# Two-layer transformer trunk: differential and indexed sparse attention, squared-ReLU MLPs

A Trainium2 kernel in Tile, and a series of changes to it. Each change is traced through the code, then its result is given.

`unit` streams each weight block from HBM into `raw`, ScalarE rounds it to the F32R tile `hi`, and VectorE keeps the remainder in `lo`. `mm3` then forms a product as three TensorE matmuls (high by high, high by low, low by high) accumulated in one PSUM tile. The eight PSUM banks are shared by two tags of four slots each: `acc` for the long projections and `wk` for transposes, attention scores and most MLP hidden blocks. Attention work is written as generators: `spawn` runs one up to its first non-zero pause, and each `tick` inside `mm3` counts pauses down, so that small matmuls are issued between those of a projection. Semaphores come from the recorded reads and writes of each tile, and a tile's slot is freed when all its accesses are done.

## The inputs

The reference program's inputs, by name, type and shape:

~~~text
x: float32 [1, 256, 1024]
positions: int32 [1, 256]
norm_mix: float32 [2, 1024]
norm_mlp: float32 [2, 1024]
mlp_w1: float32 [2, 1024, 4096]
mlp_w2: float32 [2, 4096, 1024]
diff_w_in: float32 [1, 1024, 3072]
diff_q_norm: float32 [1, 64]
diff_k_norm: float32 [1, 64]
diff_lam_q1: float32 [1, 64]
diff_lam_k1: float32 [1, 64]
diff_lam_q2: float32 [1, 64]
diff_lam_k2: float32 [1, 64]
diff_subln: float32 [1, 128]
diff_w_out: float32 [1, 1024, 1024]
dsa_w_in: float32 [1, 1024, 2376]
dsa_cq_norm: float32 [1, 256]
dsa_w_uq: float32 [1, 256, 1024]
dsa_w_uq_idx: float32 [1, 256, 512]
dsa_q_norm: float32 [1, 64]
dsa_k_norm: float32 [1, 64]
dsa_w_out: float32 [1, 1024, 1024]
~~~

## The kernel

This version passes the check below.

~~~python
import math
from contextlib import ExitStack
import numpy as np
import concourse.bass as bass
import concourse.tile as tile
from concourse import mybir
from concourse._compat import with_exitstack
F32 = mybir.dt.float32
F32R = mybir.dt.float32r
I32 = mybir.dt.int32
AF = mybir.ActivationFunctionType
OP = mybir.AluOpType
AX = mybir.AxisListType
D = 1024
S = 256
FF = 4096
EPS = 1e-6
BIG = 1.0e30
LAM_INIT = 0.8 - 0.6 * math.exp(-0.3 * 0)
RND = 12582912.0
C_NORM = 0
C_GT = 32
C_SUB = 36
C_CQ = 37
C_ROPE = 40
C_INV = 120
C_ID = 128
C_LAM = 256
C_END = 512
INV_FREQ = [1.0, 0.1939227432012558, 0.03760603070259094, 0.007292664609849453,
            0.0014142135623842478, 0.00027424818836152554, 5.3182957344688475e-05, 1.0313385246263351e-05]
PAUSE = {"idx scores 1": 1, "idx transposes 0": 1, "idx transposes 1": 36, "q1 transposes 0": 1,
         "out0": 1, "out1": 2, "out2": 24, "out3": 27}
@with_exitstack
def trunk(ctx: ExitStack, tc: tile.TileContext, x_in, pos_in, pack_in, wf, out):
    nc = tc.nc
    E = ctx.enter_context
    const = E(tc.tile_pool(name="const", bufs=1))
    wraw = E(tc.tile_pool(name="wraw", bufs=3))
    wsp = E(tc.tile_pool(name="wsp", bufs=4))
    act = E(tc.tile_pool(name="act", bufs=8))
    qkp = E(tc.tile_pool(name="qkp", bufs=8))
    sc = E(tc.tile_pool(name="sc", bufs=2))
    tiny = E(tc.tile_pool(name="tiny", bufs=4))
    psum = E(tc.tile_pool(name="psum", bufs=8, space=bass.MemoryType.PSUM))
    mm = nc.tensor.matmul
    def acc():
        return psum.tile([128, 512], F32, name="acc", bufs=4)
    def wk():
        return psum.tile([128, 512], F32, name="wk", bufs=4)
    x = [const.tile([128, D], F32, name=f"x{t}") for t in range(2)]
    pack = const.tile([128, C_END], F32, name="pack")
    posi = const.tile([128, 2], I32, name="posi")
    def load_x(t, n):
        nc.sync.dma_start(x[t][:, n * 512:(n + 1) * 512], x_in[t * 128:(t + 1) * 128, n * 512:(n + 1) * 512])
    nc.scalar.preload_act_table_set("trig_and_small")
    load_x(0, 0)
    nc.scalar.dma_start(pack[:, :C_LAM], pack_in[:, :C_LAM])
    nc.scalar.dma_start(posi, pos_in)
    ident = pack[:, C_ID:C_ID + 128]
    cmask = const.tile([128, 384], F32, name="cmask")
    vt = const.tile([128, 2, D], F32, name="vt")
    nc.vector.memset(vt[:, 0, :128], 0.0)
    nc.gpsimd.memset(cmask, 0.0)
    nc.gpsimd.memset(cmask[0:64, 64:128], BIG)
    nc.gpsimd.memset(cmask[0:64, 320:384], BIG)
    for _ in range(7):
        mm(wk()[:, :128], vt[:, 0, :128], vt[:, 0, :128], start=True, stop=True)
    def pause(stage):
        return PAUSE.get(stage, 0)
    side = []
    inside = [False]
    def advance(e, to_end=False):
        was, inside[0] = inside[0], True
        while e in side and (to_end or e[0] <= 0):
            try:
                e[0] = next(e[1])
            except StopIteration:
                side.remove(e)
        inside[0] = was
    def spawn(gen):
        e = [0, gen]
        side.append(e)
        advance(e)
        return e
    def need(*es):
        for e in es:
            advance(e, True)
    def tick():
        if not inside[0]:
            for e in list(side):
                e[0] -= 1
                advance(e)
    off = [0]
    def unit(cols=2048, dmas=1, pieces=1, between=None):
        raw = wraw.tile([128, 2048], F32, name="raw")
        hi = wsp.tile([128, 2048], F32R, name="whi")
        lo = wsp.tile([128, 2048], F32R, name="wlo")
        src = bass.AP(tensor=wf.tensor, offset=wf.offset + off[0], ap=[[cols, 128], [1, cols]])
        off[0] += 128 * cols
        step = cols // dmas
        for i in range(dmas):
            c = slice(i * step, (i + 1) * step)
            nc.sync.dma_start(raw[:, c], src[:, c])
            if between is not None and i == 0:
                between()
        step = cols // pieces
        for i in range(pieces):
            c = slice(i * step, (i + 1) * step)
            nc.scalar.activation(hi[:, c], raw[:, c], AF.Copy)
            nc.vector.tensor_tensor(lo[:, c], raw[:, c], hi[:, c].bitcast(F32), op=OP.subtract)
        return hi[:, :cols], lo[:, :cols]
    def mm3(ps, ah, al, wh, wl, first, last):
        mm(ps, ah, wh, start=first, stop=False)
        tick()
        mm(ps, ah, wl, start=False, stop=False)
        tick()
        mm(ps, al, wh, start=False, stop=last)
        tick()
    eps = const.tile([128, 1], F32, name="eps")
    nc.vector.memset(eps, EPS)
    tables = []
    def rsqrt(ss, parts, shape, scon=None):
        v = tiny.tile(shape, F32, name="rs_v")
        y = tiny.tile(shape, F32, name="rs_y")
        a = tiny.tile(shape, F32, name="rs_a")
        r = tiny.tile(shape, F32, name="rs_r", bufs=6)
        with tc.issue_after(tables[0]):
            for i, m in parts:
                nc.vector.tensor_scalar(v[i], ss[i], m, EPS, op0=OP.mult, op1=OP.add)
                nc.scalar.activation(y[i], ss[i], AF.Ln, bias=eps[:, 0:1], scale=m)
            nc.scalar.activation(y, y, AF.Exp, scale=-0.5)
        nc.vector.tensor_tensor(a, y, y, op=OP.mult)
        nc.vector.scalar_tensor_tensor(a, a, -0.5, v, op0=OP.mult, op1=OP.mult)
        if scon is not None:
            nc.vector.tensor_tensor(y, y, scon, op=OP.mult)
        nc.vector.scalar_tensor_tensor(r, a, 1.5, y, op0=OP.add, op1=OP.mult)
        return r
    def rsqrt_start(v, shape):
        y = tiny.tile(shape, F32, name="rs_y")
        a = tiny.tile(shape, F32, name="rs_a")
        nc.vector.tensor_scalar(y.bitcast(I32), v.bitcast(I32), -0.5, float(0x5f3759df),
                                op0=OP.mult, op1=OP.add)
        for _ in range(3):
            nc.vector.tensor_tensor(a, y, y, op=OP.mult)
            nc.vector.scalar_tensor_tensor(a, a, -0.5, v, op0=OP.mult, op1=OP.mult)
            nc.vector.scalar_tensor_tensor(y, a, 1.5, y, op0=OP.add, op1=OP.mult)
        return y
    def row_scale(need_s):
        ss = tiny.tile([128, 2], F32, name="rowss")
        for t in range(2):
            j = sc.tile([128, D], F32, name="qn")
            with tc.issue_after(behind[0]):
                nc.scalar.activation(j, x[t], AF.Square, accum_out=ss[:, t:t + 1])
        v = tiny.tile([128, 2], F32, name="rowv")
        nc.vector.tensor_scalar(v, ss, 1.0 / D, EPS, op0=OP.mult, op1=OP.add)
        s2 = tiny.tile([128, 2], F32, name="rows2")
        nc.vector.reciprocal(s2, v)
        s = None
        if need_s:
            s = const.tile([128, 2], F32, name=f"srow{need_s}")
            nc.vector.tensor_copy(s, rsqrt_start(v, [128, 2]))
        return s, s2
    def new_h():
        return [[act.tile([128, 4, 256], F32R, name="act") for _ in range(2)] for _ in range(2)]
    behind = []
    def make_h(h, gc, t, n, js=(0, 1)):
        hi, lo = h[n]
        for j in js:
            ps = wk()[:, :256]
            for i in range(2):
                c = n * 4 + j * 2 + i
                nc.tensor.transpose(ps[:, i * 128:(i + 1) * 128], x[t][:, c * 128:(c + 1) * 128], ident)
            ops = [((slice(None), j * 2 + i, slice(t * 128, t * 128 + 128)), ps[:, i * 128:(i + 1) * 128],
                    pack[:, gc + n * 4 + j * 2 + i:gc + n * 4 + j * 2 + i + 1]) for i in range(2)]
            for o, p, g in ops:
                behind[:] = [nc.scalar.activation(hi[o], p, AF.Copy, scale=g).ins]
            for o, p, g in ops:
                nc.vector.scalar_tensor_tensor(lo[o], p, g, hi[o].bitcast(F32), op0=OP.mult, op1=OP.subtract)
    def lhs(h, kt, t):
        hi, lo = h[kt // 4]
        c = slice(t * 128, t * 128 + 128)
        return hi[:, kt % 4, c], lo[:, kt % 4, c]
    def project(ps, h, parts, n):
        nk = sum(p[2] for p in parts)
        k0 = 0
        for wh, wl, cnt in parts:
            wh = wh.rearrange("p (k n) -> p k n", n=n)
            wl = wl.rearrange("p (k n) -> p k n", n=n)
            for t in range(2):
                for i in range(cnt):
                    k = k0 + i
                    ah, al = lhs(h, k, t)
                    mm3(ps[t], ah, al, wh[:, i], wl[:, i], k == 0, k == nk - 1)
            k0 += cnt
    def quad(us):
        return [(wh, wl, 4) for wh, wl in us]
    rc = const.tile([128, 2, 5, 16], F32, name="rc")
    rsn = const.tile([128, 2, 5, 16], F32, name="rsn")
    def rope_tables():
        ve = nc.gpsimd
        posf = const.tile([128, 2], F32, name="posf")
        ve.tensor_copy(posf, posi)
        shp = [128, 2, 8]
        ang = const.tile(shp, F32, name="ang")
        for t in range(2):
            ve.tensor_scalar(ang[:, t], pack[:, C_INV:C_INV + 8], posf[:, t:t + 1], None, op0=OP.mult)
        tp = const.tile(shp, F32, name="tp")
        n = const.tile(shp, F32, name="rn")
        nh = const.tile(shp, F32, name="rnh")
        def take(v, m, c):
            ve.tensor_scalar(tp, m, c, None, op0=OP.mult)
            ve.tensor_tensor(v, v, tp, op=OP.subtract)
        def whole(o, v, c):
            ve.tensor_scalar(o, v, c, RND, op0=OP.mult, op1=OP.add)
            ve.tensor_scalar(o, o, RND, None, op0=OP.subtract)
        two_pi = 2.0 * math.pi
        a2 = const.tile(shp, F32, name="a2")
        whole(a2, ang, 2.0 ** -24)
        take(ang, a2, 2.0 ** 24)
        c1 = math.floor(two_pi * 2 ** 9) / 2 ** 9
        c2 = math.floor((two_pi - c1) * 2 ** 21) / 2 ** 21
        whole(n, ang, 1.0 / two_pi)
        ve.tensor_scalar(nh, n, 1.0 / 2048, RND, op0=OP.mult, op1=OP.add)
        ve.tensor_scalar(nh, nh, RND, 2048.0, op0=OP.subtract, op1=OP.mult)
        nl = const.tile(shp, F32, name="rnl")
        ve.tensor_tensor(nl, n, nh, op=OP.subtract)
        for c in (c1, c2):
            take(ang, nh, c)
            take(ang, nl, c)
        take(ang, n, two_pi - c1 - c2)
        b1 = math.floor(two_pi * 2 ** 14) / 2 ** 14
        def wrap(v):
            whole(n, v, 1.0 / two_pi)
            take(v, n, b1)
            take(v, n, two_pi - b1)
        k24 = -0.8939688666801969
        kh = math.floor(k24 * 2 ** 12) / 2 ** 12
        b = const.tile(shp, F32, name="rb")
        ve.tensor_scalar(b, a2, kh, None, op0=OP.mult)
        wrap(b)
        ve.tensor_tensor(ang, ang, b, op=OP.add)
        take(ang, a2, kh - k24)
        wrap(ang)
        lim = 3.1415925
        ve.tensor_scalar(ang, ang, lim, -lim, op0=OP.min, op1=OP.max)
        sn = const.tile([128, 2, 16], F32, name="sn")
        cs = const.tile([128, 2, 16], F32, name="cs")
        hp = const.tile([128, 1], F32, name="hp")
        nc.gpsimd.memset(hp, math.pi / 2)
        nc.scalar.activation(sn[:, :, 0:8], ang, AF.Sin)
        nc.scalar.activation(b, ang, AF.Abs)
        last = nc.scalar.activation(cs[:, :, 0:8], b, AF.Sin, bias=hp[:, 0:1], scale=-1.0)
        with tc.issue_after(last.ins):
            tables.append(nc.scalar.preload_act_table_set("natural_log_exp_and_others").ins)
        ve.tensor_scalar(sn[:, :, 8:16], sn[:, :, 0:8], -1.0, None, op0=OP.mult)
        ve.tensor_copy(cs[:, :, 8:16], cs[:, :, 0:8])
        g = pack[:, C_ROPE:C_ROPE + 80].rearrange("p (a b) -> p a b", b=16)
        for t in range(2):
            ve.tensor_tensor(rc[:, t], g, cs[:, t][:, None, :].to_broadcast([128, 5, 16]), op=OP.mult)
            ve.tensor_tensor(rsn[:, t], g, sn[:, t][:, None, :].to_broadcast([128, 5, 16]), op=OP.mult)
    def rope(v, t, ty, ng, ns, eng):
        shape = [128, ng, ns, 16]
        xv = v.rearrange("p (g s) d -> p g s d", g=ng)
        t1 = sc.tile([128, 8, 16], F32, name="rp1")[:, :ng * ns].rearrange("p (g s) d -> p g s d", g=ng)
        t2 = sc.tile([128, 8, 16], F32, name="rp2")[:, :ng * ns].rearrange("p (g s) d -> p g s d", g=ng)
        if ng == 1:
            shape = [128, ns, 16]
            xv, t1, t2 = v, t1[:, 0], t2[:, 0]
            tabs = [r[:, t, ty][:, None, :].to_broadcast(shape) for r in (rc, rsn)]
            q = lambda a, lo, hi: a[:, :, lo:hi]
        else:
            tabs = [r[:, t, ty:ty + ng][:, :, None, :].to_broadcast(shape) for r in (rc, rsn)]
            q = lambda a, lo, hi: a[:, :, :, lo:hi]
        eng.tensor_tensor(t1, q(xv, 0, 16), tabs[0], op=OP.mult)
        eng.tensor_tensor(t2, q(xv, 0, 16), tabs[1], op=OP.mult)
        eng.tensor_tensor(q(xv, 0, 8), q(t1, 0, 8), q(t2, 8, 16), op=OP.add)
        eng.tensor_tensor(q(xv, 8, 16), q(t1, 8, 16), q(t2, 0, 8), op=OP.add)
    def qk_post(ps, m, scon, ty, ng, nq, gcols, nm):
        qn = sc.tile([128, 2, 512], F32, name="qn")
        ss = tiny.tile([128, 2, 8], F32, name="qkss")
        for t in range(2):
            nc.scalar.activation(qn[:, t], ps[t], AF.Copy)
            sq = sc.tile([128, 512], F32, name="sq")
            nc.scalar.activation(sq, qn[:, t], AF.Square)
            nc.vector.tensor_reduce(ss[:, t], sq.rearrange("p (h d) -> p h d", d=64), axis=AX.X, op=OP.add)
        every = slice(None)
        parts = [((every, t), m[:, t:t + 1]) for t in range(2)]
        rs = rsqrt(ss, parts, [128, 2, 8], scon)
        for t in range(2):
            o = qn[:, t].rearrange("p (h d) -> p h d", d=64)
            if nq < 8:
                nc.vector.tensor_tensor(o[:, nq:], o[:, nq:],
                                        rs[:, t, nq:][:, :, None].to_broadcast([128, 8 - nq, 64]), op=OP.mult)
            rope(o, t, ty, ng, 8 // ng, nc.vector)
        res = []
        for b in range(2):
            yield pause(f"{nm} transposes {b}")
            pt = wk()
            for i in range(2):
                for t in range(2):
                    c = b * 256 + i * 128
                    nc.tensor.transpose(pt[:, i * 256 + t * 128:i * 256 + t * 128 + 128],
                                        qn[:, t, c:c + 128], ident)
            o = qkp.tile([128, 2, 256], F32, name="qkT")
            nc.scalar.activation(o.rearrange("p a b -> p (a b)"), pt, AF.Copy,
                                 scale=pack[:, gcols[b]:gcols[b] + 1])
            res.append(o)
        return res + [rs]
    TS = (slice(0, 128), slice(128, 384))
    def dots(q, k):
        ps = [wk() for _ in range(2)]
        for t in range(2):
            for r in range(2):
                rows = slice(64 * r, 64 * r + 64)
                mm(ps[r][:, TS[t]], q[rows, t * 128:t * 128 + 128], k[rows, 0:128 * t + 128], start=True, stop=True)
        return ps
    def scores(qT, kT, i, mask):
        res = []
        for ps in dots(qT[:, i], kT[:, i]):
            s = sc.tile([128, 384], F32, name="s", bufs=6)
            mn = tiny.tile([128, 2], F32, name="mn", bufs=8)
            for t in range(2):
                nc.vector.tensor_tensor_reduce(s[:, TS[t]], ps[:, TS[t]], mask[:, TS[t]], 1.0, 3.0e38,
                                               op0=OP.add, op1=OP.min, accum_out=mn[:, t:t + 1])
            res.append((s, mn))
        return res
    def expo(s, mn, nsc, z):
        p = s
        nb = tiny.tile([128, 2], F32, name="nb", bufs=8)
        nc.vector.scalar_tensor_tensor(nb, mn, -1.0, nsc, op0=OP.mult, op1=OP.mult)
        for t in range(2):
            nc.scalar.activation(p[:, TS[t]], s[:, TS[t]], AF.Exp, bias=nb[:, t:t + 1], scale=nsc[:, t:t + 1],
                                 accum_out=z[t])
        return p
    def to_keys(p):
        pt = wk()
        for i in range(3):
            nc.tensor.transpose(pt[:, i * 128:(i + 1) * 128], p[:, i * 128:(i + 1) * 128], ident)
        o = sc.tile([128, 384], F32, name="aT", bufs=8)
        nc.scalar.activation(o, pt[:, :384], AF.Copy)
        return o
    def weighted(ps, c, w, aT, v, vc):
        mm(ps[:, c:c + w], aT[:, 0:128], v[:, 0, vc:vc + w], start=True, stop=True)
        mm(ps[:, c + w:c + 2 * w], aT[:, 128:256], v[:, 0, vc:vc + w], start=True, stop=False)
        mm(ps[:, c + w:c + 2 * w], aT[:, 256:384], v[:, 1, vc:vc + w], start=False, stop=True)
    def out_proj(o, us, h, gc, needs=((),) * 4):
        ps = [[acc() for _ in range(2)] for _ in range(2)]
        for u, (wh, wl) in enumerate(us):
            need(*needs[u])
            wh = wh.rearrange("p (k n) -> p k n", n=D)
            wl = wl.rearrange("p (k n) -> p k n", n=D)
            for n in range(2):
                for t in range(2):
                    c = slice(n * 512, n * 512 + 512)
                    for i in range(2):
                        k = u * 2 + i
                        ah, al = lhs(o, k, t)
                        mm3(ps[t][n], ah, al, wh[:, i, c], wl[:, i, c], k == 0, k == 7)
                    if u == 3:
                        for j in range(2):
                            c = slice(n * 512 + j * 256, n * 512 + j * 256 + 256)
                            nc.vector.tensor_tensor(x[t][:, c], ps[t][n][:, j * 256:j * 256 + 256], x[t][:, c],
                                                    op=OP.add)
                            make_h(h, gc, t, n, (j,))
    def mlp(h, after):
        NB = FF // 512
        us = {}
        y = None
        def up(b):
            u1 = [unit(pieces=4 if b < 2 else 2) for _ in range(2)]
            uh = act.tile([128, 4, 256], F32R, name="act")
            ul = act.tile([128, 4, 256], F32R, name="act")
            us[b] = (uh, ul)
            w = [tuple(a.rearrange("p (k n) -> p k n", n=256) for a in u) for u in u1]
            def group(ps, m, ks):
                wh, wl = w[m // 2]
                c = slice((m % 2) * 128, (m % 2) * 128 + 128)
                for k in ks:
                    hh, hl = h[k // 4][0][:, k % 4], h[k // 4][1][:, k % 4]
                    mm(ps, wh[:, k, c], hh, start=k == 0, stop=False)
                    mm(ps, wh[:, k, c], hl, start=False, stop=False)
                    mm(ps, wl[:, k, c], hh, start=False, stop=k == 7)
            def post(ps, m, cnt):
                r = sc.tile([128, 512], F32, name="sq")[:, :cnt * 256]
                q = sc.tile([128, 512], F32, name="on")[:, :cnt * 256]
                nc.scalar.activation(r, ps, AF.Relu)
                nc.vector.tensor_tensor(q, r, r, op=OP.mult)
                oh = uh[:, m:m + cnt].rearrange("p a b -> p (a b)")
                ol = ul[:, m:m + cnt].rearrange("p a b -> p (a b)")
                nc.scalar.activation(oh, r, AF.Square)
                nc.vector.tensor_tensor(ol, q, oh.bitcast(F32), op=OP.subtract)
            if b == 0:
                pss = [(acc() if m < 2 else wk())[:, :256] for m in range(4)]
                for kk in range(2):
                    for m in range(4):
                        group(pss[m], m, range(kk * 4, kk * 4 + 4))
                for m in range(4):
                    post(pss[m], m, 1)
            else:
                for mh in range(2):
                    ps = wk()
                    for m in range(2):
                        group(ps[:, m * 256:(m + 1) * 256], mh * 2 + m, range(8))
                    post(ps, mh * 2, 2)
        up(0)
        _, s2 = row_scale(0)
        for b in range(NB):
            if b + 1 < NB:
                up(b + 1)
            if y is None:
                y = [[acc() for _ in range(2)] for _ in range(2)]
            u2 = [tuple(a.rearrange("p (k n) -> p k n", n=D) for a in unit(pieces=2)) for _ in range(2)]
            uh, ul = us.pop(b)
            last = b + 1 == NB
            order = ([(t, u, n) for t in range(2) for n in range(2) for u in range(2)] if last else
                     [(t, u, n) for u in range(2) for t in range(2) for n in range(2)])
            for t, u, n in order:
                wh, wl = u2[u]
                for i in range(2):
                    k = u * 2 + i
                    c = slice(n * 512, n * 512 + 512)
                    tc_ = slice(t * 128, t * 128 + 128)
                    mm3(y[t][n], uh[:, k, tc_], ul[:, k, tc_], wh[:, i, c], wl[:, i, c],
                        b == 0 and k == 0, last and k == 3)
                if last and u == 1:
                    for j in range(2):
                        c = slice(n * 512 + j * 256, n * 512 + j * 256 + 256)
                        nc.vector.scalar_tensor_tensor(x[t][:, c], y[t][n][:, j * 256:j * 256 + 256],
                                                       s2[:, t:t + 1], x[t][:, c], op0=OP.mult, op1=OP.add)
                        after(t, n, j)
    h = new_h()
    make_h(h, C_NORM, 0, 0)
    ua = [unit(dmas=4, pieces=4, between=lambda: load_x(0, 1))]
    make_h(h, C_NORM, 0, 1)
    for n in range(2):
        load_x(1, n)
        make_h(h, C_NORM, 1, n)
    ua.append(unit(dmas=2, pieces=4))
    nc.sync.dma_start(pack[:, C_LAM:], pack_in[:, C_LAM:])
    srow, s2 = row_scale(1)
    rope_tables()
    s2c = const.tile([128, 2], F32, name="s2c0")
    nc.vector.tensor_scalar(s2c, s2, 1.0 / 64, None, op0=OP.mult)
    scon = const.tile([128, 2, 8], F32, name="scon0")
    nc.vector.tensor_scalar(scon[:, :, 0:4], srow[:, :, None].to_broadcast([128, 2, 4]), -0.125, None, op0=OP.mult)
    nc.vector.tensor_scalar(scon[:, :, 4:8], srow[:, :, None].to_broadcast([128, 2, 4]), -1.0, None, op0=OP.mult)
    lamd = tiny.tile([128, 2], F32, name="lamd")
    for i in range(2):
        j = sc.tile([128, 64], F32, name="lamj")
        a = C_LAM + 128 * i
        nc.vector.tensor_tensor_reduce(j, pack[:, a:a + 64], pack[:, a + 64:a + 128], 1.0, 0.0,
                                       op0=OP.mult, op1=OP.add, accum_out=lamd[:, i:i + 1])
    lame = tiny.tile([128, 2], F32, name="lame")
    with tc.issue_after(tables[0]):
        nc.scalar.activation(lame, lamd, AF.Exp)
    nlam = const.tile([128, 1], F32, name="nlam")
    nc.vector.tensor_tensor(nlam, lame[:, 1:2], lame[:, 0:1], op=OP.subtract)
    nc.vector.tensor_scalar(nlam, nlam, LAM_INIT, None, op0=OP.subtract)
    gsub = const.tile([128, 1], F32, name="gsub")
    nc.vector.tensor_scalar(gsub, pack[:, C_SUB:C_SUB + 1], 1.0 - LAM_INIT, None, op0=OP.mult)
    def v_part(half, h, srow):
        ps = [acc() for _ in range(2)]
        project(ps, h, quad(take()), 512)
        for t in range(2):
            nc.scalar.activation(vt[:, t, half * 512:half * 512 + 512], ps[t], AF.Copy, scale=srow[:, t:t + 1])
    o = new_h()
    def diff_probs(ps, res, nm):
        qT, kT, rs = yield from qk_post(ps, s2c, scon, 0, 2, 4, (C_GT, C_GT + 1), nm)
        zs = tiny.tile([128, 2, 2, 2], F32, name="zs")
        aTs = []
        sts = []
        for hh in range(2):
            yield pause(f"{nm} scores {hh}")
            sts.append(scores(qT, kT, hh, cmask))
        for hh in range(2):
            z, st = zs[:, hh], sts[hh]
            p = [expo(*st[c], rs[:, :, 2 * hh + c], [z[:, c, t:t + 1] for t in range(2)]) for c in range(2)]
            rz = tiny.tile([128, 2], F32, name="rz")
            nc.vector.reciprocal(rz, z[:, 1])
            w = tiny.tile([128, 2], F32, name="w")
            nc.vector.scalar_tensor_tensor(w, z[:, 0], nlam[:, 0:1], rz, op0=OP.mult, op1=OP.mult)
            a = p[0]
            for t in range(2):
                nc.vector.scalar_tensor_tensor(a[:, TS[t]], p[1][:, TS[t]], w[:, t:t + 1],
                                               p[0][:, TS[t]], op0=OP.mult, op1=OP.add)
            yield pause(f"{nm} keys {hh}")
            aTs.append(to_keys(a))
        res += [aTs, zs]
    def diff_out(j, aTs, zs):
        ops = wk()
        for hh in range(2):
            weighted(ops, hh * 256, 128, aTs[hh], vt, (2 * j + hh) * 128)
        sq = sc.tile([128, 512], F32, name="sq")
        nc.scalar.activation(sq, ops, AF.Square)
        ss = tiny.tile([128, 2, 2], F32, name="oss")
        nc.vector.tensor_reduce(ss.rearrange("p a b -> p (a b)"), sq.rearrange("p (h d) -> p h d", d=128),
                                axis=AX.X, op=OP.add)
        z1 = zs[:, :, 0, :]
        rz = tiny.tile([128, 2, 2], F32, name="orz")
        nc.vector.reciprocal(rz, z1)
        nc.vector.tensor_tensor(ss, ss, rz, op=OP.mult)
        nc.vector.tensor_tensor(ss, ss, rz, op=OP.mult)
        rs = rsqrt(ss, [((slice(None),) * 3, 1.0 / 128)], [128, 2, 2], rz)
        on = sc.tile([128, 512], F32, name="on")
        for i in range(4):
            c = slice(i * 128, (i + 1) * 128)
            nc.scalar.activation(on[:, c], ops[:, c], AF.Copy, scale=rs[:, i // 2, i % 2:i % 2 + 1])
        yield pause(f"out{j}")
        pt = wk()
        for i in range(4):
            c = slice(i * 128, (i + 1) * 128)
            nc.tensor.transpose(pt[:, c], on[:, c], ident)
        k = 2 * j
        oh = o[k // 4][0][:, k % 4:k % 4 + 2].rearrange("p a b -> p (a b)")
        ol = o[k // 4][1][:, k % 4:k % 4 + 2].rearrange("p a b -> p (a b)")
        nc.scalar.activation(oh, pt, AF.Copy, scale=gsub[:, 0:1])
        nc.vector.scalar_tensor_tensor(ol, pt, gsub[:, 0:1], oh.bitcast(F32), op0=OP.mult, op1=OP.subtract)
    ready = []
    def pair():
        return [unit(pieces=2) for _ in range(2)]
    def take():
        return ready.pop(0) if ready else pair()
    pr = [[] for _ in range(4)]
    probs, outs = [], []
    for j in range(4):
        ps = [acc() for _ in range(2)]
        project(ps, h, quad(take() if j else ua), 512)
        if j == 0:
            ready.append(pair())
        probs.append(spawn(diff_probs(ps, pr[j], f"a{j}")))
    for n in range(2):
        v_part(n, h, srow)
        for j in (2 * n, 2 * n + 1):
            need(probs[j])
            outs.append(spawn(diff_out(j, *pr[j])))
    h = new_h()
    out_proj(o, take() + take(), h, C_NORM + 8, [[e] for e in outs])
    h1 = new_h()
    mlp(h, lambda t, n, j: make_h(h1, C_NORM + 16, t, n, (j,)))
    h = h1
    cps = [acc() for _ in range(2)]
    uc = [unit(cols=1968, pieces=2), unit(cols=1680, pieces=2)]
    ready.append(pair())
    project([p[:, :328] for p in cps], h,
            [(*uc[0], 6), (uc[1][0][:, :656], uc[1][1][:, :656], 2)], 328)
    cqh = act.tile([128, 4, 256], F32R, name="act")
    cql = act.tile([128, 4, 256], F32R, name="act")
    cq = [(cqh, cql)]
    rc2 = const.tile([128, 2], F32, name="rc2")
    qcon = const.tile([128, 2, 8], F32, name="qcon")
    smask = const.tile([128, 384], F32, name="smask")
    srow, s2 = row_scale(2)
    s2c = const.tile([128, 2], F32, name="s2c1")
    scon = const.tile([128, 2, 8], F32, name="scon1")
    def compress():
        craw = sc.tile([128, 2, 328], F32, name="qn")
        pt = wk()
        for t in range(2):
            nc.scalar.activation(craw[:, t], cps[t][:, :328], AF.Copy)
            for k in range(2):
                nc.tensor.transpose(pt[:, k * 256 + t * 128:k * 256 + t * 128 + 128],
                                    craw[:, t, k * 128:(k + 1) * 128], ident)
        for k in range(2):
            g = pack[:, C_CQ + k:C_CQ + k + 1]
            p = pt[:, k * 256:(k + 1) * 256]
            nc.scalar.activation(cqh[:, k], p, AF.Copy, scale=g)
            nc.vector.scalar_tensor_tensor(cql[:, k], p, g, cqh[:, k].bitcast(F32), op0=OP.mult, op1=OP.subtract)
        return craw
    def index(craw):
        nc.vector.tensor_scalar(s2c, s2, 1.0 / 64, None, op0=OP.mult)
        nc.vector.tensor_scalar(scon, srow[:, :, None].to_broadcast([128, 2, 8]), -1.0, None, op0=OP.mult)
        ss = tiny.tile([128, 2, 2], F32, name="css")
        for t in range(2):
            j = sc.tile([128, 512], F32, name="sq")
            nc.scalar.activation(j[:, :256], craw[:, t, :256], AF.Square, accum_out=ss[:, t, 0:1])
            nc.scalar.activation(j[:, 256:320], craw[:, t, 256:320], AF.Square, accum_out=ss[:, t, 1:2])
        nc.vector.tensor_scalar(ss[:, :, 0], ss[:, :, 0], 0.25, None, op0=OP.mult)
        rs = rsqrt(ss, [((slice(None), t), s2c[:, t:t + 1]) for t in range(2)], [128, 2, 2],
                   srow[:, :, None].to_broadcast([128, 2, 2]))
        nc.vector.scalar_tensor_tensor(rc2, rs[:, :, 0], 1.0 / 64, rs[:, :, 0], op0=OP.mult, op1=OP.mult)
        nc.vector.tensor_scalar(qcon, rs[:, :, 0:1].to_broadcast([128, 2, 8]), -0.125, None, op0=OP.mult)
        widx = const.tile([128, 2, 8], F32, name="widx")
        kin = const.tile([128, 2, 2, 64], F32, name="kin")
        for t in range(2):
            nc.vector.tensor_scalar(widx[:, t], craw[:, t, 320:328], srow[:, t:t + 1], 8.0 ** -0.5 * 64.0 ** -0.5,
                                    op0=OP.mult, op1=OP.mult)
            nc.vector.tensor_scalar(kin[:, t, 0], craw[:, t, 256:320], rs[:, t, 1:2], None, op0=OP.mult)
            rope(kin[:, t, 0:1], t, 4, 1, 1, nc.vector)
            nc.vector.tensor_copy(kin[:, t, 1], kin[:, t, 0])
        yield pause("idx queries")
        ps = [wk() for _ in range(2)]
        project(ps, cq, [(uc[1][0][:, 656:], uc[1][1][:, 656:], 2)], 512)
        yield pause("idx keys")
        pt = wk()
        for t in range(2):
            nc.tensor.transpose(pt[:, t * 128:(t + 1) * 128], kin[:, t].rearrange("p a b -> p (a b)"), ident)
        kiT = const.tile([128, 256], F32, name="kiT")
        nc.scalar.activation(kiT, pt[:, :256], AF.Copy)
        qi = sc.tile([128, 2, 512], F32, name="qn")
        for t in range(2):
            nc.scalar.activation(qi[:, t], ps[t], AF.Copy, scale=rs[:, t, 0:1])
            rope(qi[:, t].rearrange("p (h d) -> p h d", d=64), t, 4, 1, 8, nc.vector)
        qiT = []
        for b in range(2):
            yield pause(f"idx transposes {b}")
            pt = wk()
            for i in range(2):
                for t in range(2):
                    nc.tensor.transpose(pt[:, i * 256 + t * 128:i * 256 + t * 128 + 128],
                                        qi[:, t, b * 256 + i * 128:b * 256 + i * 128 + 128], ident)
            a = qkp.tile([128, 2, 256], F32, name="qkT")
            nc.scalar.activation(a.rearrange("p a b -> p (a b)"), pt, AF.Copy)
            qiT.append(a)
        score = const.tile([128, 384], F32, name="score")
        for pair in range(4):
            yield pause(f"idx scores {pair}")
            for r, dp in enumerate(dots(qiT[pair // 2][:, pair % 2], kiT)):
                hd = 2 * pair + r
                rl = sc.tile([128, 384], F32, name="s", bufs=6)
                nc.scalar.activation(rl, dp[:, :384], AF.Relu)
                for t in range(2):
                    if hd == 0:
                        nc.vector.tensor_scalar(score[:, TS[t]], rl[:, TS[t]], widx[:, t, 0:1], None, op0=OP.mult)
                    else:
                        nc.vector.scalar_tensor_tensor(score[:, TS[t]], rl[:, TS[t]], widx[:, t, hd:hd + 1],
                                                       score[:, TS[t]], op0=OP.mult, op1=OP.add)
        nc.vector.memset(score[0:64, 64:128], -3.0e38)
        nc.vector.memset(score[0:64, 320:384], -3.0e38)
        MARK = -3.4e38
        for t in range(2):
            yield pause(f"idx choice {t}")
            for it in range(8):
                m8 = tiny.tile([128, 8], F32, name="m8")
                nc.vector.max(m8, score[:, TS[t]])
                nc.vector.match_replace(score[:, TS[t]], m8, score[:, TS[t]], MARK)
            nc.vector.tensor_scalar(smask[:, TS[t]], score[:, TS[t]], MARK, BIG, op0=OP.not_equal, op1=OP.mult)
    craw = compress()
    chosen = spawn(index(craw))
    kTs, qTs = [[], []], [[], []]
    def post(res, *a):
        res += yield from qk_post(*a)
    posts = []
    for n in range(2):
        ps = [acc() for _ in range(2)]
        project(ps, h, quad(take()), 512)
        posts.append(spawn(post(kTs[n], ps, s2c, scon, 3, 1, 0, (C_GT + 3, C_GT + 3), f"k{n}")))
    uq = [a.rearrange("p (k n) -> p k n", n=D) for a in unit(pieces=2)]
    for n in range(2):
        ps = [acc() for _ in range(2)]
        c = slice(n * 512, n * 512 + 512)
        for t in range(2):
            for k in range(2):
                ah, al = lhs(cq, k, t)
                mm3(ps[t], ah, al, uq[0][:, k, c], uq[1][:, k, c], k == 0, k == 1)
        posts.append(spawn(post(qTs[n], ps, rc2, qcon, 2, 1, 8, (C_GT + 2, C_GT + 2), f"q{n}")))
    o = new_h()
    def dsa_probs(half, out):
        need(chosen, posts[half], posts[2 + half])
        rs = qTs[half][2]
        z = tiny.tile([128, 8, 2], F32, name="dz")
        st = {}
        for p in range(5):
            yield pause(f"probs {half}{p}")
            if p < 4:
                st[p] = scores(qTs[half][p // 2], kTs[half][p // 2], p % 2, smask)
            if p > 0:
                for r, (s, mn) in enumerate(st.pop(p - 1)):
                    hd = 2 * p - 2 + r
                    e = expo(s, mn, rs[:, :, hd], [z[:, hd, t:t + 1] for t in range(2)])
                    rz = tiny.tile([128, 2], F32, name="rz")
                    nc.vector.reciprocal(rz, z[:, hd])
                    for t in range(2):
                        nc.vector.tensor_scalar(e[:, TS[t]], e[:, TS[t]], rz[:, t:t + 1], None, op0=OP.mult)
                    out.append(to_keys(e))
    def dsa_out(g, aTs):
        ops = wk()
        for p in range(2):
            c = p * 256
            for r in range(2):
                rows = slice(64 * r, 64 * r + 64)
                a = aTs[2 * p + r]
                vc = (4 * g + 2 * p + r) * 64
                mm(ops[rows, c:c + 256], vt[:, 0, vc:vc + 64], a[:, 0:256], start=True, stop=False)
                mm(ops[rows, c + 128:c + 256], vt[:, 1, vc:vc + 64], a[:, 256:384], start=False, stop=True)
        k = 2 * g
        oh = o[k // 4][0][:, k % 4:k % 4 + 2].rearrange("p a b -> p (a b)")
        ol = o[k // 4][1][:, k % 4:k % 4 + 2].rearrange("p a b -> p (a b)")
        nc.scalar.activation(oh, ops, AF.Copy)
        nc.vector.tensor_tensor(ol, ops, oh.bitcast(F32), op=OP.subtract)
    for half in range(2):
        aTs = []
        probs = spawn(dsa_probs(half, aTs))
        v_part(half, h, srow)
        need(probs)
        for i in range(2):
            dsa_out(2 * half + i, aTs[4 * i:4 * i + 4])
    h = new_h()
    out_proj(o, take() + take(), h, C_NORM + 24)
    def store(t, n, j):
        if (t, n) != (1, 1) and j == 0:
            return
        c = slice(n * 512 + (j * 256 if (t, n) == (1, 1) else 0), n * 512 + j * 256 + 256)
        nc.sync.dma_start(out[t * 128:(t + 1) * 128, c], x[t][:, c])
    mlp(h, store)
def _tiles(w):
    k, n = w.shape[0] // 128, w.shape[1]
    return w.reshape(k, 128, n).transpose(1, 0, 2).reshape(-1)
def _weights(i):
    parts = []
    w = i["diff_w_in"][0]
    q, k, v = w[:, :1024], w[:, 1024:2048], w[:, 2048:]
    def add(m, rows):
        for r in range(0, m.shape[0], rows):
            parts.append(_tiles(m[r:r + rows]))
    def a(j):
        add(np.concatenate([q[:, 256 * j:256 * j + 256], k[:, 256 * j:256 * j + 256]], axis=1), 512)
    def mlp(w1, w2):
        def up(b):
            for s in range(2):
                parts.append(_tiles(w1[:, 512 * b + 256 * s:512 * b + 256 * s + 256]))
        up(0)
        for b in range(8):
            if b < 7:
                up(b + 1)
            add(w2[512 * b:512 * b + 512], 256)
    a(0)
    a(1)
    a(2)
    a(3)
    add(v[:, :512], 512)
    add(v[:, 512:], 512)
    add(i["diff_w_out"][0], 256)
    mlp(i["mlp_w1"][0], i["mlp_w2"][0])
    w = i["dsa_w_in"][0]
    c = np.concatenate([w[:, :256], w[:, 2304:]], axis=1)
    parts.append(_tiles(c[:768]))
    parts.append(np.concatenate([_tiles(m).reshape(128, -1) for m in (c[768:], i["dsa_w_uq_idx"][0])], axis=1).reshape(-1))
    add(w[:, 256:768], 512)
    add(w[:, 768:1280], 512)
    parts.append(_tiles(i["dsa_w_uq"][0]))
    add(w[:, 1280:1792], 512)
    add(w[:, 1792:2304], 512)
    add(i["dsa_w_out"][0], 256)
    mlp(i["mlp_w1"][1], i["mlp_w2"][1])
    return np.concatenate(parts)
def _pack(i):
    p = np.zeros((128, C_END), np.float32)
    for n, name in ((0, "norm_mix"), (1, "norm_mlp")):
        for layer in range(2):
            c = C_NORM + 16 * layer + 8 * n
            p[:, c:c + 8] = i[name][layer].reshape(8, 128).T
    heads = [i[n][0] for n in ("diff_q_norm", "diff_k_norm", "dsa_q_norm", "dsa_k_norm")]
    for c, g in enumerate(heads):
        for r in (0, 64):
            p[r:r + 16, C_GT + c] = 1.0
            p[r + 16:r + 64, C_GT + c] = g[16:]
        p[:, C_ROPE + 16 * c:C_ROPE + 16 * c + 16] = g[:16]
    p[:, C_ROPE + 64:C_ROPE + 80] = 1.0
    p[:, C_SUB] = i["diff_subln"][0]
    p[:, C_CQ:C_CQ + 2] = i["dsa_cq_norm"][0].reshape(2, 128).T
    p[:, C_INV:C_INV + 8] = np.array(INV_FREQ, np.float32)
    p[:, C_ID:C_ID + 128] = np.eye(128, dtype=np.float32)
    for n, name in enumerate(("q1", "k1", "q2", "k2")):
        p[:, C_LAM + 64 * n:C_LAM + 64 * n + 64] = i["diff_lam_" + name][0]
    return p
def kernel(**inputs):
    import concourse.bacc as _bacc
    from concourse.bass_utils import run_bass_kernel_spmd as _run
    i = {k: np.ascontiguousarray(v) for k, v in inputs.items()}
    arrays = {
        "in_x": np.ascontiguousarray(i["x"][0]),
        "in_pos": np.ascontiguousarray(i["positions"][0].reshape(2, 128).T),
        "in_pack": _pack(i),
        "in_w": _weights(i),
    }
    nc = _bacc.Bacc("TRN2", target_bir_lowering=False, num_devices=1)
    args = [nc.dram_tensor(n, a.shape, mybir.dt.from_np(a.dtype), kind="ExternalInput").ap()
            for n, a in arrays.items()]
    args.append(nc.dram_tensor("out_0_dram", (S, D), F32, kind="ExternalOutput").ap())
    with tile.TileContext(nc) as tc:
        trunk(tc, *args)
    r = _run(nc, [arrays], core_ids=[0])
    return r.results[0]["out_0_dram"].reshape(1, S, D)
~~~

## The check

Each version is built for the chip and then run in the instruction-level simulator with its race detector on. The run must end, and the outputs must be finite and agree with the reference within bounds. A version can fail by a data race (a PSUM bank conflict among them), a semaphore race, a deadlock, NaN or inf, wrong values, a read of memory that it has not written, or a refusal by the build. The simulator fills memory that was never written with NaN and refuses most reads of bytes that still belong to an earlier tile. Tile gives a tile its slot at its first write; tiles of one tag take their slots in the order in which the code first writes them, while other ready work may be reordered; a deadlock over slots is found when the kernel is built.

## Change 1, to the kernel above

~~~diff
--- before.py
+++ after.py
@@ -110,6 +110,12 @@
             nc.scalar.activation(hi[:, c], raw[:, c], AF.Copy)
             nc.vector.tensor_tensor(lo[:, c], raw[:, c], hi[:, c].bitcast(F32), op=OP.subtract)
         return hi[:, :cols], lo[:, :cols]
+    ROWS = (slice(0, 64), slice(64, 128))
+    def mm3_rows(ps, ah, al, wh, wl, first, last):
+        for a, w, i, j in ((ah, wh, first, False), (ah, wl, False, False), (al, wh, False, last)):
+            for p, r in zip(ps, ROWS):
+                mm(p, a[r], w[r], start=i, stop=j)
+            tick()
     def mm3(ps, ah, al, wh, wl, first, last):
         mm(ps, ah, wh, start=first, stop=False)
         tick()
@@ -181,7 +187,7 @@
         hi, lo = h[kt // 4]
         c = slice(t * 128, t * 128 + 128)
         return hi[:, kt % 4, c], lo[:, kt % 4, c]
-    def project(ps, h, parts, n):
+    def project(ps, h, parts, n, rows=None):
         nk = sum(p[2] for p in parts)
         k0 = 0
         for wh, wl, cnt in parts:
@@ -191,7 +197,7 @@
                 for i in range(cnt):
                     k = k0 + i
                     ah, al = lhs(h, k, t)
-                    mm3(ps[t], ah, al, wh[:, i], wl[:, i], k == 0, k == nk - 1)
+                    (mm3 if rows is None else mm3_rows)(ps[t], ah, al, wh[:, i], wl[:, i], k == 0, k == nk - 1)
             k0 += cnt
     def quad(us):
         return [(wh, wl, 4) for wh, wl in us]
@@ -381,6 +387,24 @@
                     mm(ps, wh[:, k, c], hh, start=k == 0, stop=False)
                     mm(ps, wh[:, k, c], hl, start=False, stop=False)
                     mm(ps, wl[:, k, c], hh, start=False, stop=k == 7)
+            def group_rows(ps, m):
+                wh, wl = w[m // 2]
+                c = slice((m % 2) * 128, (m % 2) * 128 + 128)
+                for k in range(8):
+                    hh, hl = h[k // 4][0][:, k % 4], h[k // 4][1][:, k % 4]
+                    for a, v, i, j in ((wh, hh, k == 0, False), (wh, hl, False, False), (wl, hh, False, k == 7)):
+                        for p, r in zip(ps, ROWS):
+                            mm(p, a[r, k, c], v[r], start=i, stop=j)
+            def post_rows(ps, m):
+                r = sc.tile([128, 512], F32, name="sq")
+                q = sc.tile([128, 512], F32, name="on")
+                nc.scalar.activation(r, ps[0], AF.Copy)
+                nc.vector.tensor_tensor(r, ps[1], r, op=OP.add)
+                nc.vector.scalar_tensor_tensor(q, r, 0.0, r, op0=OP.max, op1=OP.mult)
+                oh = uh[:, m:m + 2].rearrange("p a b -> p (a b)")
+                ol = ul[:, m:m + 2].rearrange("p a b -> p (a b)")
+                nc.scalar.activation(oh, q, AF.Copy)
+                nc.vector.tensor_tensor(ol, q, oh.bitcast(F32), op=OP.subtract)
             def post(ps, m, cnt):
                 r = sc.tile([128, 512], F32, name="sq")[:, :cnt * 256]
                 q = sc.tile([128, 512], F32, name="on")[:, :cnt * 256]
@@ -399,10 +423,10 @@
                     post(pss[m], m, 1)
             else:
                 for mh in range(2):
-                    ps = wk()
+                    ps = [wk() for _ in range(2)]
                     for m in range(2):
-                        group(ps[:, m * 256:(m + 1) * 256], mh * 2 + m, range(8))
-                    post(ps, mh * 2, 2)
+                        group_rows([p[:, m * 256:(m + 1) * 256] for p in ps], mh * 2 + m)
+                    post_rows(ps, mh * 2)
         up(0)
         _, s2 = row_scale(0)
         for b in range(NB):
~~~

The change adds `mm3_rows` and a `rows` option to `project`, and for every `up` block after the first splits each contraction into two 64-row halves, accumulated in separate `wk` tiles and joined by `post_rows`. Two things are to be checked: whether each half's accumulation in its `wk` bank survives the second `m` group's `start`, and whether `post_rows` leaves the squared ReLU of the full sum in `uh` and `ul`.

`wk()` is [128, 512] F32, 2 KiB per partition, one bank. `group_rows` writes columns 0:256 of two such tiles for `m` = 0 and columns 256:512 for `m` = 1, with 8 × 3 = 24 matmuls per tile and `m`. `start` is set only in the first product at `k == 0`, so the second `start` in a bank follows all 24 matmuls of `m` = 0. The Trainium skill's page "PSUM — Partial Sum Buffer" states that such a start clears the bank's written bits and not its data. Nothing adds to columns 0:256 afterwards, so they stand. Rows 0:64 and 64:128 have separate banks, so neither half's `start` clears the other's bits.

`post_rows` copies `ps[0]` to `r`, adds `ps[1]`, and only then forms `max(r, 0) * r`: the squared ReLU of the full 128-row sum. `oh` is `q` rounded to F32R and `ol` is `q` minus `oh`, over the 512 columns of `uh[:, m:m + 2]` with `m` 0 or 2. Two tiles per `mh` fit four `wk` slots, and these reads need no later `wk` tile.

Verdict: it passes the check.

Result: the version passed the check.

## Change 2, to the kernel above

~~~diff
--- before.py
+++ after.py
@@ -110,6 +110,12 @@
             nc.scalar.activation(hi[:, c], raw[:, c], AF.Copy)
             nc.vector.tensor_tensor(lo[:, c], raw[:, c], hi[:, c].bitcast(F32), op=OP.subtract)
         return hi[:, :cols], lo[:, :cols]
+    ROWS = (slice(0, 64), slice(64, 128))
+    def mm3_rows(ps, ah, al, wh, wl, first, last):
+        for a, w, i, j in ((ah, wh, first, False), (ah, wl, False, False), (al, wh, False, last)):
+            for p, r in zip(ps, ROWS):
+                mm(p, a[r], w[r], start=i, stop=j)
+            tick()
     def mm3(ps, ah, al, wh, wl, first, last):
         mm(ps, ah, wh, start=first, stop=False)
         tick()
@@ -181,7 +187,7 @@
         hi, lo = h[kt // 4]
         c = slice(t * 128, t * 128 + 128)
         return hi[:, kt % 4, c], lo[:, kt % 4, c]
-    def project(ps, h, parts, n):
+    def project(ps, h, parts, n, rows=None):
         nk = sum(p[2] for p in parts)
         k0 = 0
         for wh, wl, cnt in parts:
@@ -191,7 +197,7 @@
                 for i in range(cnt):
                     k = k0 + i
                     ah, al = lhs(h, k, t)
-                    mm3(ps[t], ah, al, wh[:, i], wl[:, i], k == 0, k == nk - 1)
+                    (mm3 if rows is None else mm3_rows)(ps[t], ah, al, wh[:, i], wl[:, i], k == 0, k == nk - 1)
             k0 += cnt
     def quad(us):
         return [(wh, wl, 4) for wh, wl in us]
@@ -280,7 +286,8 @@
         qn = sc.tile([128, 2, 512], F32, name="qn")
         ss = tiny.tile([128, 2, 8], F32, name="qkss")
         for t in range(2):
-            nc.scalar.activation(qn[:, t], ps[t], AF.Copy)
+            nc.scalar.activation(qn[:, t], ps[t][0], AF.Copy)
+            nc.vector.tensor_tensor(qn[:, t], ps[t][1], qn[:, t], op=OP.add)
             sq = sc.tile([128, 512], F32, name="sq")
             nc.scalar.activation(sq, qn[:, t], AF.Square)
             nc.vector.tensor_reduce(ss[:, t], sq.rearrange("p (h d) -> p h d", d=64), axis=AX.X, op=OP.add)
@@ -460,10 +467,12 @@
     gsub = const.tile([128, 1], F32, name="gsub")
     nc.vector.tensor_scalar(gsub, pack[:, C_SUB:C_SUB + 1], 1.0 - LAM_INIT, None, op0=OP.mult)
     def v_part(half, h, srow):
-        ps = [acc() for _ in range(2)]
-        project(ps, h, quad(take()), 512)
-        for t in range(2):
-            nc.scalar.activation(vt[:, t, half * 512:half * 512 + 512], ps[t], AF.Copy, scale=srow[:, t:t + 1])
+        ps = [[acc() for _ in range(2)] for _ in range(2)]
+        project(ps, h, quad(take()), 512, True)
+        for t in range(2):
+            v = vt[:, t, half * 512:half * 512 + 512]
+            nc.scalar.activation(v, ps[t][0], AF.Copy, scale=srow[:, t:t + 1])
+            nc.vector.scalar_tensor_tensor(v, ps[t][1], srow[:, t:t + 1], v, op0=OP.mult, op1=OP.add)
     o = new_h()
     def diff_probs(ps, res, nm):
         qT, kT, rs = yield from qk_post(ps, s2c, scon, 0, 2, 4, (C_GT, C_GT + 1), nm)
@@ -524,8 +533,8 @@
     pr = [[] for _ in range(4)]
     probs, outs = [], []
     for j in range(4):
-        ps = [acc() for _ in range(2)]
-        project(ps, h, quad(take() if j else ua), 512)
+        ps = [[acc() for _ in range(2)] for _ in range(2)]
+        project(ps, h, quad(take() if j else ua), 512, True)
         if j == 0:
             ready.append(pair())
         probs.append(spawn(diff_probs(ps, pr[j], f"a{j}")))
@@ -642,17 +651,17 @@
         res += yield from qk_post(*a)
     posts = []
     for n in range(2):
-        ps = [acc() for _ in range(2)]
-        project(ps, h, quad(take()), 512)
+        ps = [[acc() for _ in range(2)] for _ in range(2)]
+        project(ps, h, quad(take()), 512, True)
         posts.append(spawn(post(kTs[n], ps, s2c, scon, 3, 1, 0, (C_GT + 3, C_GT + 3), f"k{n}")))
     uq = [a.rearrange("p (k n) -> p k n", n=D) for a in unit(pieces=2)]
     for n in range(2):
-        ps = [acc() for _ in range(2)]
+        ps = [[acc() for _ in range(2)] for _ in range(2)]
         c = slice(n * 512, n * 512 + 512)
         for t in range(2):
             for k in range(2):
                 ah, al = lhs(cq, k, t)
-                mm3(ps[t], ah, al, uq[0][:, k, c], uq[1][:, k, c], k == 0, k == 1)
+                mm3_rows(ps[t], ah, al, uq[0][:, k, c], uq[1][:, k, c], k == 0, k == 1)
         posts.append(spawn(post(qTs[n], ps, rc2, qcon, 2, 1, 8, (C_GT + 2, C_GT + 2), f"q{n}")))
     o = new_h()
     def dsa_probs(half, out):
~~~

The change splits the contraction of the query, key and value projections into two 64-row halves with separate `acc` tiles, which `qk_post` and `v_part` add together. Two things are to be checked: whether the four `acc` slots that one projection now fills are released before the next projection first writes its own, and whether every caller of `qk_post` passes a pair of half sums for each `t`.

`acc` has four slots and `project` now fills four: `ps[0][0]`, `ps[0][1]`, `ps[1][0]`, `ps[1][1]`. In `qk_post` the copy of `ps[t][0]` and the add of `ps[t][1]` stand before the first `yield`, and `spawn` runs a generator at once, so all four reads are issued before the next projection's first matmul. They write `qn`, whose earlier readers go to SBUF or `wk`, never to `acc`. `v_part` reads its four tiles directly after `project`. `compress` reads `cps` before the `k0` projection. Every slot wait therefore points backwards. `mm3_rows` ticks three times a call, as `mm3` does, so the pauses count alike.

`qk_post` is reached from `diff_probs` and from `post`, the latter for `k{n}` and `q{n}`. The loops feeding them all build `[[acc() for _ in range(2)] for _ in range(2)]`; the first two pass `True` to `project`, and the `q` loop calls `mm3_rows` itself. `index` and the `cps` projection keep flat lists and leave `rows` as `None`. Each half has its own bank, `start` and `stop`, and 64 + 64 rows make the full contraction.

Verdict: it passes the check.

Result: the version passed the check.

## Change 3, on top of change 1

~~~diff
--- before.py
+++ after.py
@@ -286,7 +286,8 @@
         qn = sc.tile([128, 2, 512], F32, name="qn")
         ss = tiny.tile([128, 2, 8], F32, name="qkss")
         for t in range(2):
-            nc.scalar.activation(qn[:, t], ps[t], AF.Copy)
+            nc.scalar.activation(qn[:, t], ps[t][0], AF.Copy)
+            nc.vector.tensor_tensor(qn[:, t], ps[t][1], qn[:, t], op=OP.add)
             sq = sc.tile([128, 512], F32, name="sq")
             nc.scalar.activation(sq, qn[:, t], AF.Square)
             nc.vector.tensor_reduce(ss[:, t], sq.rearrange("p (h d) -> p h d", d=64), axis=AX.X, op=OP.add)
@@ -484,10 +485,12 @@
     gsub = const.tile([128, 1], F32, name="gsub")
     nc.vector.tensor_scalar(gsub, pack[:, C_SUB:C_SUB + 1], 1.0 - LAM_INIT, None, op0=OP.mult)
     def v_part(half, h, srow):
-        ps = [acc() for _ in range(2)]
-        project(ps, h, quad(take()), 512)
-        for t in range(2):
-            nc.scalar.activation(vt[:, t, half * 512:half * 512 + 512], ps[t], AF.Copy, scale=srow[:, t:t + 1])
+        ps = [[acc() for _ in range(2)] for _ in range(2)]
+        project(ps, h, quad(take()), 512, True)
+        for t in range(2):
+            v = vt[:, t, half * 512:half * 512 + 512]
+            nc.scalar.activation(v, ps[t][0], AF.Copy, scale=srow[:, t:t + 1])
+            nc.vector.scalar_tensor_tensor(v, ps[t][1], srow[:, t:t + 1], v, op0=OP.mult, op1=OP.add)
     o = new_h()
     def diff_probs(ps, res, nm):
         qT, kT, rs = yield from qk_post(ps, s2c, scon, 0, 2, 4, (C_GT, C_GT + 1), nm)
@@ -548,8 +551,8 @@
     pr = [[] for _ in range(4)]
     probs, outs = [], []
     for j in range(4):
-        ps = [acc() for _ in range(2)]
-        project(ps, h, quad(take() if j else ua), 512)
+        ps = [[acc() for _ in range(2)] for _ in range(2)]
+        project(ps, h, quad(take() if j else ua), 512, True)
         if j == 0:
             ready.append(pair())
         probs.append(spawn(diff_probs(ps, pr[j], f"a{j}")))
@@ -666,17 +669,17 @@
         res += yield from qk_post(*a)
     posts = []
     for n in range(2):
-        ps = [acc() for _ in range(2)]
-        project(ps, h, quad(take()), 512)
+        ps = [[acc() for _ in range(2)] for _ in range(2)]
+        project(ps, h, quad(take()), 512, True)
         posts.append(spawn(post(kTs[n], ps, s2c, scon, 3, 1, 0, (C_GT + 3, C_GT + 3), f"k{n}")))
     uq = [a.rearrange("p (k n) -> p k n", n=D) for a in unit(pieces=2)]
     for n in range(2):
-        ps = [acc() for _ in range(2)]
+        ps = [[acc() for _ in range(2)] for _ in range(2)]
         c = slice(n * 512, n * 512 + 512)
         for t in range(2):
             for k in range(2):
                 ah, al = lhs(cq, k, t)
-                mm3(ps[t], ah, al, uq[0][:, k, c], uq[1][:, k, c], k == 0, k == 1)
+                mm3_rows(ps[t], ah, al, uq[0][:, k, c], uq[1][:, k, c], k == 0, k == 1)
         posts.append(spawn(post(qTs[n], ps, rc2, qcon, 2, 1, 8, (C_GT + 2, C_GT + 2), f"q{n}")))
     o = new_h()
     def dsa_probs(half, out):
~~~

The change has `project` and `mm3_rows` accumulate the query, key and value projections as two 64-row halves in separate `acc` tiles, added in `qk_post` and `v_part`. Two things are to be checked: whether `vt` holds both halves scaled by `srow` before it is read, and whether each group of four `acc` tiles can get its slots from readers that do not wait on later `acc` writes.

`v_part` writes `vt[:, t, half * 512:half * 512 + 512]` twice: ScalarE stores `ps[t][0]` times `srow[:, t:t + 1]`, then VectorE stores `ps[t][1]` times the same column plus `v`. The second reads what the first wrote, so they are ordered, and the result is the scaled sum. `diff_out` for `j` = 0, 1 reads columns 0:512, and for `j` = 2, 3 columns 512:1024; `dsa_out` splits likewise for `g`. Each is issued after the `v_part` of its half, so its matmuls wait for the second write.

Each of these projections takes all four `acc` slots, and `compress` reads the two `cps` tiles before `k0`. The readers in `qk_post` precede its first `yield` and run inside `spawn`; they need a `qn` slot, of which there are two. In the second layer `qi` holds one until its transposes, behind pauses of 1 and 36 ticks. The `k0` projection makes 16 `mm3_rows` calls, 48 ticks, so `qi` is read out by tick 37, into `wk`, before `k0` reaches `qk_post`. The readers in `v_part` write `vt`, whose earlier readers write `wk`. No reader waits on a later `acc` write.

Verdict: it passes the check.

Result: the version passed the check.

## Change 4, on top of change 3

~~~diff
--- before.py
+++ after.py
@@ -551,8 +551,8 @@
     pr = [[] for _ in range(4)]
     probs, outs = [], []
     for j in range(4):
-        ps = [[acc() for _ in range(2)] for _ in range(2)]
-        project(ps, h, quad(take() if j else ua), 512, True)
+        ps = [acc() for _ in range(2)]
+        project(ps, h, quad(take() if j else ua), 512)
         if j == 0:
             ready.append(pair())
         probs.append(spawn(diff_probs(ps, pr[j], f"a{j}")))
~~~

The change returns the four query-key projections of the first layer to one `acc` tile per `t`, accumulated over all 128 rows by `mm3`, and leaves the other projections that were in halves as they are. Two things are to be checked: whether the `ps` handed through `diff_probs` has the structure that `qk_post` indexes, and whether the `acc` slots are released in time for the `v_part` calls that follow.

In the loop over `j`, `ps` is now a list of two `acc` tiles, each [128, 512]. `project` gets no `rows`, calls `mm3(ps[t], ...)`, and accumulates whole tiles without trouble. The list then goes unchanged through `spawn(diff_probs(ps, pr[j], f"a{j}"))` to `qk_post`, which the version it starts from wrote for pairs. There `ps[t]` is the tile itself, so `ps[t][0]` selects its partition 0 and drops that dimension. What is left is the 512 columns, which now stand in the partition position. The output `qn[:, t]` has 128 partitions and 512 columns. The activation `nc.scalar.activation(qn[:, t], ps[t][0], AF.Copy)` thus has operands of 128 and 512 partitions, which cannot match.

For `acc`, each such projection takes two of four slots, and its releasing reads are this activation and the add of `ps[t][1]`, which has the same wrong index. `spawn` advances the generator at once, so the activation is met at `j` = 0, `t` = 0, before any `v_part` is traced. The build stops there and no slot question arises.

Verdict: the build refuses it.

Result: the version was refused by the build.

~~~text
AssertionError: activation partition size mismatch: AP[0] has 128 partitions, AP[1] has 512 partitions
  line 84, in spawn: advance(e)
  line 77, in advance: e[0] = next(e[1])
  line 496, in diff_probs: qT, kT, rs = yield from qk_post(ps, s2c, scon, 0, 2, 4, (C_GT, C_GT + 1), nm)
  line 289, in qk_post: nc.scalar.activation(qn[:, t], ps[t][0], AF.Copy)
~~~

## Change 5, on top of change 3

~~~diff
--- before.py
+++ after.py
@@ -485,12 +485,10 @@
     gsub = const.tile([128, 1], F32, name="gsub")
     nc.vector.tensor_scalar(gsub, pack[:, C_SUB:C_SUB + 1], 1.0 - LAM_INIT, None, op0=OP.mult)
     def v_part(half, h, srow):
-        ps = [[acc() for _ in range(2)] for _ in range(2)]
-        project(ps, h, quad(take()), 512, True)
-        for t in range(2):
-            v = vt[:, t, half * 512:half * 512 + 512]
-            nc.scalar.activation(v, ps[t][0], AF.Copy, scale=srow[:, t:t + 1])
-            nc.vector.scalar_tensor_tensor(v, ps[t][1], srow[:, t:t + 1], v, op0=OP.mult, op1=OP.add)
+        ps = [acc() for _ in range(2)]
+        project(ps, h, quad(take()), 512)
+        for t in range(2):
+            nc.scalar.activation(vt[:, t, half * 512:half * 512 + 512], ps[t], AF.Copy, scale=srow[:, t:t + 1])
     o = new_h()
     def diff_probs(ps, res, nm):
         qT, kT, rs = yield from qk_post(ps, s2c, scon, 0, 2, 4, (C_GT, C_GT + 1), nm)
~~~

The change returns `v_part` to one `acc` tile per `t`, accumulated over all 128 rows, and copies it into `vt` with one scaled activation. Two things are to be checked: whether the `ps` that `v_part` builds matches what `project` and the copy into `vt` expect, and whether two-tile and four-tile uses of `acc` can follow one another within its four slots.

`v_part` builds two `acc` tiles of [128, 512] and calls `project(ps, h, quad(take()), 512)`. With `rows` left at `None`, `project` chooses `mm3`, which takes `ps[t]` as one output: 8 values of `k`, 24 matmuls, `start` at `k == 0` and `stop` at `k == 7`, over all 128 rows. The activation reads that same `ps[t]` whole, [128, 512] into `vt[:, t, half * 512:half * 512 + 512]`, scaled by `srow[:, t:t + 1]`. This `ps` stays inside `v_part`; `qk_post`, which indexes pairs, gets its lists from other loops, and those still build pairs.

In the first layer the `acc` uses run 4, 4, 4, 4, then 2 and 2 in `v_part`, then 4 in `out_proj`, then 2 and 4 in `mlp`. Each of the first four groups is read in `qk_post` before any `yield`, inside `spawn`. The two `v_part` groups then take two freed slots each, and their activations are issued before `out_proj` first writes. The second layer runs 2 for `cps`, 4, 4, 4, 4, 2, 2, 4, then 2 and 4 in `mlp`, with `compress` reading `cps` first. Between them `diff_out`, `dsa_probs` and `dsa_out` use no `acc` tile, so each wait is on an earlier read.

Verdict: it passes the check.

Result: the version passed the check.
